# A change to a kernel

A Trainium2 kernel in raw Bass. Each change is traced through the code before it is run; then its result is given, and at the end why.

## The inputs

From the reference program:

~~~python
D_MODEL = 1024
BATCH = 1
SEQ = 256
DEPTH = 1
CHUNK = 64
ATTN_HEADS = 8
ATTN_KV_HEADS = 2
HEAD_DIM = 64
ATTN_WIDTH = ATTN_HEADS * HEAD_DIM
KV_WIDTH = ATTN_KV_HEADS * HEAD_DIM
ATTN_SCALE = HEAD_DIM ** -0.5
IDX_HEADS = 4
IDX_DIM = 64
IDX_ROPE_DIM = 32
IDX_SCALE = (IDX_HEADS ** -0.5) * (IDX_DIM ** -0.5)
IDX_TOPK_MAX = 256
QUERY_BLOCK = 128
POOL_GROUPS = 4
POOL_WINDOWS = (2, 4, 8, 16)
POOL_WIDTH = 512
POOL_GROUP_DIM = POOL_WIDTH // POOL_GROUPS
N_EXPERTS = 32
TOP_K = 4
EXPERT_DIM = D_MODEL
SWIGLU_ALPHA = 1.702
SWIGLU_LIMIT = 7.0
EXPERT_BLOCK = 256
ROPE_THETA = 10000.0
NORM_EPS = 1e-6
IN_SPLITS = (ATTN_WIDTH, KV_WIDTH, KV_WIDTH, IDX_HEADS * IDX_DIM, IDX_DIM, IDX_HEADS, POOL_WIDTH, D_MODEL, D_MODEL)
IN_WIDTH = ATTN_WIDTH + 2 * KV_WIDTH + IDX_HEADS * IDX_DIM + IDX_DIM + IDX_HEADS + POOL_WIDTH + 2 * D_MODEL
kernel_name = "hybrid_dsa_pool_moe_block"
_drawn_inputs = setup_inputs
def setup_inputs(seed: int = 0) -> dict:
    key = jax.random.key(seed)
    ks = jax.random.split(key, 24)
    L = DEPTH
    def normal(k, shape, scale):
        return jax.random.normal(k, shape, jnp.float32) * scale
    x = normal(ks[0], (BATCH, SEQ, D_MODEL), 1.0)
    offsets = jax.random.randint(ks[1], (BATCH, 1), 0, 16, dtype=jnp.int32) * CHUNK
    positions = jnp.arange(SEQ, dtype=jnp.int32)[None, :] + offsets
    return {
        "x": x,
        "positions": positions,
        "norm1_g": 1.0 + normal(ks[2], (L, D_MODEL), 0.05),
        "w_in": normal(ks[3], (L, D_MODEL, IN_WIDTH), D_MODEL ** -0.5),
        "q_norm_g": 1.0 + normal(ks[4], (L, HEAD_DIM), 0.05),
        "k_norm_g": 1.0 + normal(ks[5], (L, HEAD_DIM), 0.05),
        "idx_k_norm_g": 1.0 + normal(ks[6], (L, IDX_DIM), 0.05),
        "idx_k_norm_b": normal(ks[7], (L, IDX_DIM), 0.05),
        "w_branch_attn": normal(ks[8], (L, ATTN_WIDTH, D_MODEL), ATTN_WIDTH ** -0.5),
        "pool_mix_w": normal(ks[9], (L, POOL_GROUPS, POOL_GROUP_DIM, POOL_GROUP_DIM), POOL_GROUP_DIM ** -0.5),
        "pool_scale": 1.0 + normal(ks[10], (L, POOL_WIDTH), 0.05),
        "w_branch_pool": normal(ks[11], (L, POOL_WIDTH, D_MODEL), POOL_WIDTH ** -0.5),
        "w_out": normal(ks[12], (L, D_MODEL, D_MODEL), D_MODEL ** -0.5),
        "norm2_g": 1.0 + normal(ks[13], (L, D_MODEL), 0.05),
        "router_w": normal(ks[14], (L, D_MODEL, N_EXPERTS), D_MODEL ** -0.5),
        "router_b": normal(ks[15], (L, N_EXPERTS), 0.01),
        "w_gate_up": normal(ks[16], (L, N_EXPERTS, D_MODEL, 2 * EXPERT_DIM), D_MODEL ** -0.5),
        "b_gate_up": normal(ks[17], (L, N_EXPERTS, 2 * EXPERT_DIM), 0.02),
        "w_down": normal(ks[18], (L, N_EXPERTS, EXPERT_DIM, D_MODEL), EXPERT_DIM ** -0.5),
        "b_down": normal(ks[19], (L, N_EXPERTS, D_MODEL), 0.02),
    }
def setup_inputs(seed=0):
    import zlib
    import numpy as np
    out = dict(_drawn_inputs(seed))
    spreads = {}
    factors = {'q_norm_g': 2.762, 'b_gate_up': 5.549, 'b_down': 6.459}
    for name, (base, spread) in spreads.items():
        noise = np.random.default_rng([zlib.crc32(name.encode()), seed]).standard_normal(out[name].shape)
        drawn = base * np.exp(spread * noise) if base else spread * noise
        out[name] = __import__('jax').numpy.asarray(drawn.astype(out[name].dtype))
    for name, factor in factors.items():
        out[name] = (out[name] * factor).astype(out[name].dtype)
    return out
~~~

## The kernel

This version passes the check below. Parts that the changes do not touch are left out, as marked.

~~~python
import concourse.bass as bass
from concourse import mybir
from contextlib import ExitStack
P = 128
SEQ = 256
D = 1024
NB = SEQ // P
KC = D // P
HEADS, KV, HD = 8, 2, 64
IH, ID, IROPE = 4, 64, 32
CHUNK = 64
N_SEL = 64
GROUPS, PW = 4, 512
WINDOWS = (2, 4, 8, 16)
E, TOPK = 32, 4
T = 64
PAIRS = E // 2
BANK = 512
C_Q, C_K, C_QI, C_KI, C_POOL, C_GA, C_GP = 0, 512, 768, 1024, 1092, 1604, 2628
IN_W = 3652
EPS = 1e-6
SCALE = HD ** -0.5
IDX_SCALE = (IH ** -0.5) * (ID ** -0.5)
ALPHA, LIMIT = 1.702, 7.0
K_IDENT, K_TRI, K_ONES, K_IOTA, K_INVF = 0, 128, 256, 384, 448
K_W = 480
R_QG, R_KG, R_IG, R_IB, R_RB = 0, 64, 128, 192, 256
R_W = 288
P_G1, P_PS, P_G2 = 0, 8, 12
P_W = 20
GU_SLOTS, DN_SLOTS = 8, 2
SLOTS = GU_SLOTS + DN_SLOTS
HALVES = 12
PRE_UNITS = 24
EARLY = 5
UW = 4096
HW = 2048
NEG_MASK = -3.0e38
REPL = -3.4e38
PAD = -3.39e38
BIG_RANK = 1.0e6
TWO_PI = 6.283185307179586
MAGIC = 12582912.0
# ... lines 44 to 49 left out
def block_kernel(nc, x_d, pos_d, w_in, w_a, w_b, w_out, mix_d, router_d, w_gu, w_dn, b_dn,
                 consts_d, bands_d, rows_d, cols_d, bgu_d, out_d):
    f32, i32 = mybir.dt.float32, mybir.dt.int32
    ALU = mybir.AluOpType
    ACT = mybir.ActivationFunctionType
    AX = mybir.AxisListType.X
    ctx = ExitStack()
    with ctx:
        def sb(name, width, dt=f32, parts=P):
            return ctx.enter_context(nc.sbuf_tensor(name, [parts, width], dt))
        def sem(name):
            return ctx.enter_context(nc.semaphore(name))
        def v3(ap, a):
            return ap.rearrange("p (a n) -> p a n", a=a)
        def v4(ap, a, b):
            return ap.rearrange("p (a b n) -> p a b n", a=a, b=b)
        slot = [sb(f"slot{s}", UW) for s in range(SLOTS)]
        gu_slot = [slot[s] for s in (0, 1, 6, 7, 2, 9, 3, 8)]
        dn_slot = [slot[4], slot[5]]
        half = [slot[s // 2][:, HW * (s % 2):HW * (s % 2) + HW] for s in range(HALVES)]
        kvx_t, q_t, pool_t = slot[6][:, 0:1160], slot[6][:, 1160:2184], slot[6][:, 2184:3208]
        kidup_t, kiT_t = slot[6][:, 3208:3464], slot[6][:, 3464:3720]
        ptb, rt_t = slot[7][:, 0:3072], slot[7][:, 3072:4096]
        qT_t, attnT_t, kqT_t = (slot[8][:, 1024 * j:1024 * j + 1024] for j in range(3))
# ... lines 74 to 77 left out
        selg1 = sb("selg1", 256)
# ... lines 79 to 87 left out
        cols = sb("cols", P_W)
        bgu_t = sb("bgu", E * KC * 2)
        small = sb("small", 256)
# ... lines 91 to 96 left out
        gat_t = sb("gates", NB * E)
# ... lines 98 to 104 left out
        hT = v3(hT_t[:, :], KC)
        siga, sigp = v3(siga_t[:, :], NB), v3(sigp_t[:, :], NB)
# ... lines 107 to 111 left out
        kidup = v3(kidup_t[:, :], NB)
        score, pen = v3(rt_t[:, 0:512], NB), v3(rt_t[:, 512:1024], NB)
        attnT = v3(attnT_t, 4)
        bands = v4(bands_t, GROUPS, 3)
        mixw = v3(mixw_t[:, :], GROUPS)
        relu = v3(rel, 4)
        att = [v3(rel, HEADS), v3(xn_t[:, :], HEADS)]
        PT = [ptb[:, 0:1024].rearrange("p (k h q) -> p k h q", k=1, h=HEADS),
              ptb[:, 1024:3072].rearrange("p (k h q) -> p k h q", k=2, h=HEADS)]
        work = v3(work_t, NB)
        mixedT, pooledT = v3(kqT_t, GROUPS), v3(pooledT_t, GROUPS)
# ... lines 123 to 133 left out
        bd_sb, gatesT = dsb[0:2 * E, 512:1024], consts[0:2 * E, K_TRI:K_TRI + SEQ]
        rw = v3(selgT[:, 0:KC * E], KC)
        bank = [ctx.enter_context(nc.psum_tensor(f"bank{j}", [P, BANK], f32)) for j in range(8)]
        PAIR_BANKS = [(0, 1), (2, 3), (4, 5)]
        TB = [bank[6], bank[7]]
        SUM = [[bank[4], bank[0]], [bank[5], bank[1]]]
        GB, DB, TU, XY, SB = bank[0:2], bank[2], [bank[3], bank[6]], bank[4:6], bank[7]
        unit_in = [sem(f"unit_in{s}") for s in range(HALVES)]
        unit_used = [sem(f"unit_used{s}") for s in range(HALVES)]
        gu_in = [sem(f"gu_in{s}") for s in range(GU_SLOTS)]
        gu_used = [sem(f"gu_used{s}") for s in range(GU_SLOTS)]
        dn_in = [sem(f"dn_in{j}") for j in range(DN_SLOTS)]
        dn_used = [sem(f"dn_used{j}") for j in range(DN_SLOTS)]
        bgu_in, g2_in, turned_ready, turned_read = sem("bgu_in"), sem("g2_in"), sem("turned_ready"), sem("turned_read")
        x_in = [sem("x_in0"), sem("x_in1")]
        ident_in, cols_in, small_in, late_in = sem("ident_in"), sem("cols_in"), sem("small_in"), sem("late_in")
        rw_in, bd_in = sem("rw_in"), sem("bd_in")
        dve_step = sem("dve_step")
        xn_ready = sem("xn_ready")
        t_ready = sem("t_ready")
        t_read = [sem("t_read0"), sem("t_read1")]
        job_ready, job_read = sem("job_ready"), sem("job_read")
# ... lines 156 to 178 left out
        JOBS = ["T0", "T1", "S", "X0", "X1", "Y0", "Y1", "Y2", "Y3"]
# ... lines 180 to 191 left out
        def gu_src(e, i):
            return w_gu[bass.ds(e * D + i * 2 * P, 2 * P), :].rearrange("(p k) n -> p (k n)", k=2)
        def dn_src(e, j):
            return w_dn[bass.ds(e * D + j * 4 * P, 4 * P), :].rearrange("(p k) n -> p (k n)", k=4)
        (TJ_X, TJ_K, TJ_QI, TJ_KI, TJ_L0, TJ_L1, TJ_Q, TJ_MIX, TJ_POOL, TJ_S0, TJ_S1,
         TJ_P0, TJ_P1, TJ_O, TJ_M, TJ_H2, TJ_R, TJ_RANK) = (
            0, 4, 5, 6, 7, 9, 11, 19, 23, 13, 15, 21, 25, 29, 31, ((35, 36), (38, 40)), (37, 41), (39, 42))
        BJ_WB, BJ_WA, BJ_WO = 8, 10, 12
        def short_read(eng, n):
            eng.wait_ge(t_read[0], (n + 1) // 2)
            eng.wait_ge(t_read[1], n // 2)
        LAST_OF_BRANCH = {17: 2 * (BJ_WB + NB), 19: 2 * (BJ_WA + NB), 23: 2 * (BJ_WO + NB)}
        block = ctx.enter_context(nc.Block())
        @block.sync
        def _(sp):
            sp.dma_start(x[:, 0, :], x_d[0:P, :]).then_inc(x_in[0], 16)
            def unit_free(u):
                if u < 16 and u % 2 == 1:
                    sp.wait_ge(job_ready, u + 1)
                elif u in LAST_OF_BRANCH:
                    sp.wait_ge(job_ready, LAST_OF_BRANCH[u])
                else:
                    sp.wait_ge(unit_used[u % HALVES], u // HALVES + 1 if u % 2 == 0 else 1)
            def pre_unit(u):
                s = u % HALVES
                if u >= HALVES:
                    unit_free(u - HALVES)
                src, w = pre_unit_src(u)
                k = 4 if u < 16 else 2
                sp.dma_start(v3(half[s][:, 0:w], k), src).then_inc(unit_in[s], 16)
            def load_gu(i, e):
                sp.dma_start(gu_slot[i][:, :], gu_src(e, i % 4)).then_inc(gu_in[i], 16)
            def load_dn(j, e):
                sp.dma_start(dn_slot[j][:, :], dn_src(e, j)).then_inc(dn_in[j], 16)
            def halves_used(s):
                for u in (2 * s, 2 * s + 1):
                    unit_free(HALVES + u)
            pre_unit(0)
            sp.dma_start(x[:, 1, :], x_d[P:2 * P, :]).then_inc(x_in[1], 16)
            for u in range(1, PRE_UNITS):
                pre_unit(u)
            for j in range(DN_SLOTS):
                sp.sem_inc(dn_in[j], 16)
            for s in range(2):
                halves_used(s)
                load_gu(s, 0)
            sp.wait_ge(t_ready, TJ_O + 2)
            load_gu(2, 0)
            load_gu(3, 0)
            halves_used(2)
            load_gu(4, 1)
            sp.wait_ge(job_ready, 2 * (BJ_WB + NB))
            load_gu(5, 1)
            halves_used(3)
            load_gu(6, 1)
            sp.wait_ge(job_ready, 2 * (BJ_WA + NB))
            load_gu(7, 1)
            for j in range(DN_SLOTS):
                halves_used(4 + j)
                load_dn(j, 0)
            def gates_a(expert, used, first=0, end=4):
                for i in range(first, end):
# ... lines 254 to 303 left out
        def _(pool_e):
# ... lines 305 to 312 left out
            for k in range(2):
                for m in range(2):
                    pool_e.dma_start(g2_t[64 * m:64 * m + 64, k:KC:2],
                                     cols_d[k:P:2, P_G2 + m:P_G2 + KC:2], allow_slow_non_contiguous=True).then_inc(g2_in, 16)
            pool_e.wait_ge(t_ready, TJ_M + 4)
            for h in range(2):
                pool_e.dma_start(bd_sb[E * h:E * h + E, :], b_dn[:, 512 * h:512 * h + 512]).then_inc(bd_in, 16)
            pool_e.wait_ge(merged_ready, NB)
            pool_e.dma_start(rw, router_d.rearrange("(k p) e -> p k e", p=P)).then_inc(rw_in, 16)
        @block.scalar
        def _(act):
# ... lines 324 to 338 left out
            def job(j, dst):
                for b in range(NB):
                    act.wait_ge(job_ready, 2 * j + b + 1)
                    n = groups[j][1]
                    src = bank[PAIR_BANKS[j % 3][b]][:, 0:n]
                    nc.scalar.activation(dst[:, b, :], src, ACT.Copy, scale=small[:, 128 + b:129 + b]).then_inc(job_read, 1)
            def gate_job(j, dst, half):
                for b in range(NB):
                    act.wait_ge(job_ready, 2 * j + b + 1)
                    src = bank[PAIR_BANKS[j % 3][b]][:, :]
                    nc.scalar.activation(dst[:, b, half * 512:half * 512 + 512], src, ACT.Sigmoid,
                                         scale=small[:, 128 + b:129 + b]).then_inc(job_read, 1)
            def tcopy(j, dst, n=BANK, func=ACT.Copy):
                act.wait_ge(t_ready, j + 1)
                src = TB[j % 2][:, 0:n]
                if len(dst.shape) == 3:
                    src = v3(src, dst.shape[1])
                if len(dst.shape) == 4:
                    src = v4(src, dst.shape[1], dst.shape[2])
                nc.scalar.activation(dst, src, func).then_inc(t_read[j % 2], 1)
# ... lines 359 to 362 left out
            root(140, 16, 3)
            job(3, pool)
            tcopy(TJ_K, kT.rearrange("p k (b t) -> p b k t", b=NB))
            tcopy(TJ_QI, qiT.rearrange("p k (b t) -> p b k t", b=NB))
            tcopy(TJ_KI, kiT_t[:, :], SEQ)
            for par in range(2):
                tcopy(TJ_L0 + par, relu[:, par::2, 0:P], 2 * P, ACT.Relu)
            act.wait_ge(relu_used, 1)
            for par in range(2):
                tcopy(TJ_L1 + par, relu[:, par::2, :], BANK, ACT.Relu)
            gate_job(4, siga, 0)
            for b in range(NB):
                tcopy(TJ_Q + b, qT[:, :, b * P:b * P + P])
            gate_job(5, siga, 1)
            for b in range(NB):
                act.wait_ge(att_masked, b + 1)
                for h in range(HEADS):
# ... lines 380 to 382 left out
                if b == 0:
                    for j in range(2):
                        tcopy(TJ_MIX + j, mixedT[:, 2 * j:2 * j + 2, :])
            gate_job(6, sigp, 0)
            tcopy(TJ_P0, PT[0][:, 0, 0:4, :])
            tcopy(TJ_P1, PT[1][:, 0, 0:4, :])
            tcopy(TJ_P1 + 2, PT[1][:, 1, 0:4, :])
            gate_job(7, sigp, 1)
            for b in range(NB):
                tcopy(TJ_O + b, attnT[:, :, b * P:b * P + P])
            for j in (0, 2):
# ... lines 394 to 439 left out
                nc.scalar.activation(x[:, b, 0:512], SUM[b][0][:, :], ACT.Copy).then_inc(out_ready[0], 1)
        @block.vector
        def _(dve):
            steps = [0]
            def step(ins):
                steps[0] += 1
                ins.then_inc(dve_step, 1)
                dve.wait_ge(dve_step, steps[0])
            V = nc.vector
# ... lines 449 to 534 left out
            scaled(q4, HEADS, 140, rows[:, R_QG:R_QG + HD])
            rope(q4, [q4], HEADS, 32, 1).then_inc(roped, 1)
            dve.wait_ge(roped, 4)
            for b in range(NB):
                nk = P * (b + 1)
                short_read(dve, (TJ_L0, TJ_L1)[b] + 2)
                step(V.tensor_scalar(score[:, b, 0:nk], relu[:, 0, 0:nk], wi3[:, b, 0:1], None, ALU.mult))
# ... lines 542 to 549 left out
                top = small[:, 196:204]
                src = score[:, b, 0:nk]
                for r in range(N_SEL // 8):
                    step(V.max(out=top, in_=src))
                    step(V.match_replace(out=work[:, b, 0:nk], in_to_replace=top, in_values=src, imm_value=REPL))
                    src = work[:, b, 0:nk]
                step(V.tensor_scalar(pen[:, b, 0:nk], work[:, b, 0:nk], -3.395e38, -1.0e30, ALU.is_gt, ALU.mult))
            for b in range(NB):
                nk = P * (b + 1)
                per = BANK // nk
                first = TJ_S0 if b == 0 else TJ_S1
                if b == 1:
                    dve.wait_ge(t_ready, TJ_X + 4)
                for j in range(HEADS // per):
                    dve.wait_ge(t_ready, first + j + 1)
                    h0 = 4 * (j // 2) + j % 2 if b == 1 else j
                    V.scalar_tensor_tensor(out=att[b][:, h0:h0 + 2 * per - 1:2, :], in0=v3(TB[(first + j) % 2][:, :], per),
                                           scalar=SCALE, in1=pen[:, b, 0:nk].unsqueeze(1).to_broadcast([P, per, nk]),
                                           op0=ALU.mult, op1=ALU.add).then_inc(t_read[(first + j) % 2], 1)
                short_read(dve, first + HEADS // per)
                mx = small[:, 156 + 8 * b:164 + 8 * b]
                step(V.tensor_reduce(out=mx, in_=att[b], op=ALU.max, axis=AX))
                V.tensor_scalar(mx, mx, -1.0, None, ALU.mult).then_inc(att_masked, 1)
            for b in range(NB):
                nk = P * (b + 1)
                sums = small[:, 172 + 8 * b:180 + 8 * b]
                dve.wait_ge(att_exp, 8 * (b + 1))
                step(V.reciprocal(sums, sums))
                V.tensor_tensor(att[b], att[b], sums.unsqueeze(2).to_broadcast([P, HEADS, nk]), ALU.mult).then_inc(prob_ready, 1)
            def tcopy(j, dst):
                dve.wait_ge(t_ready, j + 1)
                V.tensor_copy(dst, v3(TB[j % 2][:, :], 4)).then_inc(t_read[j % 2], 1)
            def take_pooled(j):
                dve.wait_ge(t_ready, TJ_POOL + j + 1)
                V.tensor_tensor(pooledT[:, 2 * j:2 * j + 2, :], v3(TB[(TJ_POOL + j) % 2][:, :], 2),
                                cols[:, P_PS + 2 * j:P_PS + 2 * j + 2].unsqueeze(2).to_broadcast([P, 2, SEQ]),
                                ALU.mult).then_inc(t_read[(TJ_POOL + j) % 2], 1)
            tcopy(TJ_P0 + 1, PT[0][:, 0, 4:8, :])
            for j in range(2):
                take_pooled(j)
            tcopy(TJ_P1 + 1, PT[1][:, 0, 4:8, :])
            tcopy(TJ_P1 + 3, PT[1][:, 1, 4:8, :])
            dve.wait_ge(job_read, 16)
            def gated(j0, b, gate):
                j = j0 + b
                for h in range(2):
                    dve.wait_ge(job_ready, 2 * j + 1 + h)
                    V.tensor_tensor(gate[:, b, 512 * h:512 * h + 512], bank[PAIR_BANKS[j % 3][h]][:, :],
                                    gate[:, b, 512 * h:512 * h + 512], ALU.mult).then_inc(job_read, 1)
            for b in range(NB):
                gated(BJ_WB, b, sigp)
# ... lines 601 to 614 left out
            def residual(b, h):
                j = BJ_WO + b
                dve.wait_ge(job_ready, 2 * j + 1 + h)
                V.tensor_tensor(x[:, b, 512 * h:512 * h + 512], bank[PAIR_BANKS[j % 3][h]][:, :],
                                x[:, b, 512 * h:512 * h + 512], ALU.add).then_inc(job_read, 1)
                dve.wait_ge(job_read, 2 * j + 1 + h)
                dve.sem_inc(x2_ready, 1)
# ... lines 622 to 762 left out
        def _(pe):
            MM = nc.tensor.matmul
# ... lines 765 to 778 left out
                    ins = nc.tensor.transpose(dst[:, k * P:k * P + P], s, ident)
                ins.then_inc(t_ready, 1)
            def unit(u):
                s = u % HALVES
                pe.wait_ge(unit_in[s], 16 * (u // HALVES + 1))
                return half[s]
            def free_unit(u, ins):
                ins.then_inc(unit_used[u % HALVES], 1)
            def free_banks(j):
                if j >= 3:
                    pe.wait_ge(job_read, 2 * (j - 2))
            def projection(j, between=None, under={}):
                free_banks(j)
                n = groups[j][1]
                for half in range(2):
                    u = 2 * j + half
                    w = v3(unit(u)[:, 0:4 * n], 4)
                    for b in range(NB):
                        for k in range(4):
                            kc = 4 * half + k
                            for call in under.get(8 * half + 4 * b + k, ()):
                                call()
                            ins = MM(bank[PAIR_BANKS[j % 3][b]][:, 0:n], hT[:, kc, b * P:b * P + P], w[:, k, :],
                                     start=kc == 0, stop=kc == KC - 1)
                            if between is not None and (half, b, k) == (0, 0, 1):
                                between()
                        if between is not None and (half, b) == (0, 0):
                            short_read(pe, TJ_X + 4)
                        if half == 0 and b == 1:
                            free_unit(u, ins)
                        if half == 1:
                            ins.then_inc(job_ready, 1)
            def branch(b, j0, u0, nk, lhs, between=()):
                j = j0 + b
                free_banks(j)
                for k in range(nk):
                    for at, call in between:
                        if k == at:
                            call()
                    u = u0 + k // 2
                    w = v3(unit(u)[:, :], 2)
                    for h in range(2):
                        ins = MM(bank[PAIR_BANKS[j % 3][h]][:, :], lhs[:, k, b * P:b * P + P], w[:, k % 2, 512 * h:512 * h + 512],
                                 start=k == 0, stop=k == nk - 1)
                        if k == nk - 1:
                            ins.then_inc(job_ready, 1)
                    if b == NB - 1 and k % 2 == 1 and k < nk - 1:
                        free_unit(u, ins)
            pe.wait_ge(ident_in, 16)
            def turn_x(b):
                pe.wait_ge(x_in[b], 16)
                for g in range(2):
# ... lines 831 to 852 left out
            def index_scores(b):
                short_read(pe, TJ_KI + 1)
                nk = P * (b + 1)
                j = (TJ_L0, TJ_L1)[b]
                dst = [t_job(j + par) for par in range(2)]
                for i in range(2):
                    for par in range(2):
                        r = 64 * par
                        ins = MM(dst[par][:, i * nk:i * nk + nk], qiT[r:r + 64, i, b * P:b * P + P], kiT_t[r:r + 64, 0:nk],
                                 start=True, stop=True)
                        if i == 1:
                            ins.then_inc(t_ready, 1)
            def turn_q(b):
                pe.wait_ge(roped, 4)
                transposes(TJ_Q + b, [qq[:, b, P * g:P * g + P] for g in range(4)])
            def scores(b, pair):
                short_read(pe, TJ_Q + 2)
                nk = P * (b + 1)
                per = BANK // nk
                j = (TJ_S0, TJ_S1)[b] + 2 * pair
                dst = [t_job(j + par) for par in range(2)]
                for i in range(per):
                    for par in range(2):
                        h = 4 * pair + par + 2 * i
                        r = 64 * par
                        ins = MM(dst[par][:, i * nk:i * nk + nk], qT[r:r + 64, h // 2, b * P:b * P + P], kT[r:r + 64, h // 4, 0:nk],
                                 start=True, stop=True)
                        if i == per - 1:
                            ins.then_inc(t_ready, 1)
            def turn_probs(b, kb, g):
                pe.wait_ge(prob_ready, b + 1)
                transposes((TJ_P0, TJ_P1)[b] + 2 * kb + g,
                           [att[b][:, 4 * g + i, kb * P:kb * P + P] for i in range(4)])
            def mix(j):
                pe.wait_ge(late_in, 32)
                pe.wait_ge(job_read, 8)
                dst = t_job(TJ_MIX + j)
                for i in range(2):
                    g = 2 * j + i
                    MM(dst[:, i * SEQ:i * SEQ + P], pool[:, 0, g * P:g * P + P], bands[:, g, 0, :], start=True, stop=True)
                    MM(dst[:, i * SEQ + P:(i + 1) * SEQ], pool[:, 0, g * P:g * P + P], bands[:, g, 1, :], start=True, stop=False)
                    ins = MM(dst[:, i * SEQ + P:(i + 1) * SEQ], pool[:, 1, g * P:g * P + P], bands[:, g, 2, :], start=False, stop=True)
                ins.then_inc(t_ready, 1)
            def pooled(j):
                short_read(pe, TJ_MIX + 2)
                dst = t_job(TJ_POOL + j)
                for i in range(2):
                    g = 2 * j + i
                    ins = MM(dst[:, i * SEQ:(i + 1) * SEQ], mixw[:, g, :], mixedT[:, g, :], start=True, stop=True)
                ins.then_inc(t_ready, 1)
            def attended(b):
                short_read(pe, TJ_P1 + 4)
                dst = t_job(TJ_O + b)
                for kv in range(KV):
                    for par in range(2):
                        for kb in range(b + 1):
                            h0 = 4 * kv + par
                            ins = MM(dst[64 * par:64 * par + 64, kv * 2 * P:(kv + 1) * 2 * P],
                                     kvqi[:, kb, P + 64 * kv:P + 64 * kv + 64], PT[b][:, kb, h0:h0 + 3:2, :],
                                     start=kb == 0, stop=kb == b)
                ins.then_inc(t_ready, 1)
            projection(4, under={2: [turn_k], 4: [turn_qi], 6: [turn_ki], 9: [lambda: index_scores(0)],
                                 12: [lambda: index_scores(1)]})
            projection(5, under={4: [lambda: turn_q(0)], 6: [lambda: turn_q(1)], 13: [lambda: scores(0, 0)]})
            projection(6, under={1: [lambda: scores(1, 0)], 4: [lambda: scores(1, 1)], 6: [lambda: mix(0)],
                                 8: [lambda: mix(1)]})
            projection(7, under={1: [lambda: turn_probs(0, 0, 0)], 3: [lambda: turn_probs(0, 0, 1)],
                                 5: [lambda: pooled(0)], 7: [lambda: pooled(1)],
                                 9: [lambda: turn_probs(1, 0, 0)], 11: [lambda: turn_probs(1, 0, 1)],
                                 13: [lambda: turn_probs(1, 1, 0)], 15: [lambda: turn_probs(1, 1, 1)]})
            short_read(pe, TJ_POOL + 2)
            branch(0, BJ_WB, 16, 4, pooledT, ((2, lambda: attended(0)), (3, lambda: attended(1))))
            branch(1, BJ_WB, 16, 4, pooledT)
            short_read(pe, TJ_O + 2)
            branch(0, BJ_WA, 18, 4, attnT)
            def turn_merged(b):
# ... lines 929 to 977 left out
            for h in range(2):
                for k in range(KC):
# ... lines 980 to 985 left out
                    if h == 1 and k == 6:
                        ranks(0)
                    u = 20 + k // 2
                    ins = MM(bank[PAIR_BANKS[(BJ_WO + 1) % 3][h]][:, :], hT[:, k, P:2 * P],
                             v3(unit(u)[:, :], 2)[:, k % 2, 512 * h:512 * h + 512], start=k == 0, stop=k == KC - 1)
                    if k == KC - 1:
                        ins.then_inc(job_ready, 1)
# ... lines 993 to 1168 left out
def kernel(**inputs):
# ... lines 1170 to 1176 left out
    cols = np.concatenate([a["norm1_g"].reshape(KC, P).T, a["pool_scale"].reshape(GROUPS, P).T,
                           a["norm2_g"].reshape(KC, P).T], axis=1)
# ... lines 1179 to 1189 left out
    args = [nc.dram_tensor(k, v.shape, mb.dt.from_np(v.dtype), kind="ExternalInput").ap() for k, v in arrays.items()]
    out = nc.dram_tensor("out_dram", (SEQ, D), mb.dt.float32, kind="ExternalOutput").ap()
# ... lines 1192 to 1195 left out
~~~

## The check

Each version is built for the chip and then run in the instruction-level simulator with its race detector on. The run must end, and the outputs must be finite and agree with the reference within bounds. A version can fail by a data race, a semaphore race, a deadlock, NaN or inf, wrong values, a read of memory that it has not written, or a refusal by the build. The simulator fills memory that was never written with NaN and refuses most reads of bytes that still belong to an earlier tile.

## Change 1, to the kernel above

~~~diff
--- before.py
+++ after.py
@@ -64,8 +64,8 @@
         def v4(ap, a, b):
             return ap.rearrange("p (a b n) -> p a b n", a=a, b=b)
         slot = [sb(f"slot{s}", UW) for s in range(SLOTS)]
-        gu_slot = [slot[s] for s in (0, 1, 6, 7, 2, 9, 3, 8)]
-        dn_slot = [slot[4], slot[5]]
+        gu_slot = [slot[s] for s in (0, 1, 6, 7, 3, 9, 4, 8)]
+        dn_slot = [slot[5], slot[2]]
         half = [slot[s // 2][:, HW * (s % 2):HW * (s % 2) + HW] for s in range(HALVES)]
         kvx_t, q_t, pool_t = slot[6][:, 0:1160], slot[6][:, 1160:2184], slot[6][:, 2184:3208]
         kidup_t, kiT_t = slot[6][:, 3208:3464], slot[6][:, 3464:3720]
@@ -112,6 +112,10 @@
         kidup = v3(kidup_t[:, :], NB)
         score, pen = v3(rt_t[:, 0:512], NB), v3(rt_t[:, 512:1024], NB)
         attnT = v3(attnT_t, 4)
+        s1, s2, s3, s4 = (v3(t, 4) for t in (ptb[:, 0:512], ptb[:, 512:1024], attnT_t[:, 0:512], attnT_t[:, 512:1024]))
+        a11, a12, a21, a22 = hT[:, 0:4, 0:P], hT[:, 4:8, 0:P], hT[:, 0:4, P:2 * P], hT[:, 4:8, P:2 * P]
+        gate_w = [[half[8], half[10], half[9], half[11]], [half[0], half[2], half[1], half[3]]]
+        t1_t, t2_t = half[4], half[5]
         bands = v4(bands_t, GROUPS, 3)
         mixw = v3(mixw_t[:, :], GROUPS)
         relu = v3(rel, 4)
@@ -134,18 +138,23 @@
         bd_sb, gatesT = dsb[0:2 * E, 512:1024], consts[0:2 * E, K_TRI:K_TRI + SEQ]
         rw = v3(selgT[:, 0:KC * E], KC)
         bank = [ctx.enter_context(nc.psum_tensor(f"bank{j}", [P, BANK], f32)) for j in range(8)]
-        PAIR_BANKS = [(0, 1), (2, 3), (4, 5)]
+        PAIR = [(0, 1), (2, 3), (4, 5), (0, 1), (4, 5), (0, 1), (2, 3), (4, 5), (0, 1), (2, 3)]
+        GATE_BANKS = [[bank[j] for j in (2, 3, 4, 5)], [bank[j] for j in (0, 1, 2, 3)]]
         TB = [bank[6], bank[7]]
         SUM = [[bank[4], bank[0]], [bank[5], bank[1]]]
         GB, DB, TU, XY, SB = bank[0:2], bank[2], [bank[3], bank[6]], bank[4:6], bank[7]
         unit_in = [sem(f"unit_in{s}") for s in range(HALVES)]
         unit_used = [sem(f"unit_used{s}") for s in range(HALVES)]
+        sums_ready, part_ready = sem("sums_ready"), [sem("part_ready0"), sem("part_ready1")]
+        prod_done, prod_read = sem("prod_done"), sem("prod_read")
+        p1_copied, gate_done = sem("p1_copied"), sem("gate_done")
         gu_in = [sem(f"gu_in{s}") for s in range(GU_SLOTS)]
         gu_used = [sem(f"gu_used{s}") for s in range(GU_SLOTS)]
         dn_in = [sem(f"dn_in{j}") for j in range(DN_SLOTS)]
         dn_used = [sem(f"dn_used{j}") for j in range(DN_SLOTS)]
         bgu_in, g2_in, turned_ready, turned_read = sem("bgu_in"), sem("g2_in"), sem("turned_ready"), sem("turned_read")
         x_in = [sem("x_in0"), sem("x_in1")]
+        filled = sem("filled")
         ident_in, cols_in, small_in, late_in = sem("ident_in"), sem("cols_in"), sem("small_in"), sem("late_in")
         rw_in, bd_in = sem("rw_in"), sem("bd_in")
         dve_step = sem("dve_step")
@@ -195,27 +204,38 @@
             return w_dn[bass.ds(e * D + j * 4 * P, 4 * P), :].rearrange("(p k) n -> p (k n)", k=4)
         (TJ_X, TJ_K, TJ_QI, TJ_KI, TJ_L0, TJ_L1, TJ_Q, TJ_MIX, TJ_POOL, TJ_S0, TJ_S1,
          TJ_P0, TJ_P1, TJ_O, TJ_M, TJ_H2, TJ_R, TJ_RANK) = (
-            0, 4, 5, 6, 7, 9, 11, 19, 23, 13, 15, 21, 25, 29, 31, ((35, 36), (38, 40)), (37, 41), (39, 42))
-        BJ_WB, BJ_WA, BJ_WO = 8, 10, 12
+            0, 4, 5, 6, 7, 9, 11, 19, 21, 13, 15, 23, 25, 29, 31, ((35, 36), (38, 40)), (37, 41), (39, 42))
+        BJ_WB, BJ_WA, BJ_WO = 4, 6, 8
         def short_read(eng, n):
             eng.wait_ge(t_read[0], (n + 1) // 2)
             eng.wait_ge(t_read[1], n // 2)
+        def half_of(u):
+            return u if u < HALVES else (0, 1, 2, 3, 6, 7, 8, 9, 10, 11, 4, 5)[u - HALVES]
+        N_PROD, N_SUM = 7, 7
         LAST_OF_BRANCH = {17: 2 * (BJ_WB + NB), 19: 2 * (BJ_WA + NB), 23: 2 * (BJ_WO + NB)}
         block = ctx.enter_context(nc.Block())
         @block.sync
         def _(sp):
             sp.dma_start(x[:, 0, :], x_d[0:P, :]).then_inc(x_in[0], 16)
             def unit_free(u):
-                if u < 16 and u % 2 == 1:
+                if u < 8 and u % 2 == 1:
                     sp.wait_ge(job_ready, u + 1)
+                elif u < 8:
+                    sp.wait_ge(unit_used[u], 1)
+                elif u < 16:
+                    sp.wait_ge(prod_done, N_PROD * (u // 4 - 1))
                 elif u in LAST_OF_BRANCH:
                     sp.wait_ge(job_ready, LAST_OF_BRANCH[u])
                 else:
-                    sp.wait_ge(unit_used[u % HALVES], u // HALVES + 1 if u % 2 == 0 else 1)
+                    sp.wait_ge(unit_used[half_of(u)], 2 if u in (16, 22) else 1)
             def pre_unit(u):
-                s = u % HALVES
-                if u >= HALVES:
-                    unit_free(u - HALVES)
+                s = half_of(u)
+                if u >= 22:
+                    sp.wait_ge(prod_done, N_PROD + 3)
+                    if u == 23:
+                        sp.wait_ge(part_ready[1], 16)
+                elif u >= HALVES:
+                    unit_free(s)
                 src, w = pre_unit_src(u)
                 k = 4 if u < 16 else 2
                 sp.dma_start(v3(half[s][:, 0:w], k), src).then_inc(unit_in[s], 16)
@@ -223,9 +243,9 @@
                 sp.dma_start(gu_slot[i][:, :], gu_src(e, i % 4)).then_inc(gu_in[i], 16)
             def load_dn(j, e):
                 sp.dma_start(dn_slot[j][:, :], dn_src(e, j)).then_inc(dn_in[j], 16)
-            def halves_used(s):
-                for u in (2 * s, 2 * s + 1):
-                    unit_free(HALVES + u)
+            def units_used(u):
+                for i in range(2):
+                    unit_free(u + i)
             pre_unit(0)
             sp.dma_start(x[:, 1, :], x_d[P:2 * P, :]).then_inc(x_in[1], 16)
             for u in range(1, PRE_UNITS):
@@ -233,21 +253,21 @@
             for j in range(DN_SLOTS):
                 sp.sem_inc(dn_in[j], 16)
             for s in range(2):
-                halves_used(s)
+                units_used(12 + 2 * s)
                 load_gu(s, 0)
             sp.wait_ge(t_ready, TJ_O + 2)
             load_gu(2, 0)
             load_gu(3, 0)
-            halves_used(2)
+            units_used(16)
             load_gu(4, 1)
             sp.wait_ge(job_ready, 2 * (BJ_WB + NB))
             load_gu(5, 1)
-            halves_used(3)
+            units_used(18)
             load_gu(6, 1)
             sp.wait_ge(job_ready, 2 * (BJ_WA + NB))
             load_gu(7, 1)
             for j in range(DN_SLOTS):
-                halves_used(4 + j)
+                units_used(20 + 2 * j)
                 load_dn(j, 0)
             def gates_a(expert, used, first=0, end=4):
                 for i in range(first, end):
@@ -314,6 +334,24 @@
                 for m in range(2):
                     pool_e.dma_start(g2_t[64 * m:64 * m + 64, k:KC:2],
                                      cols_d[k:P:2, P_G2 + m:P_G2 + KC:2], allow_slow_non_contiguous=True).then_inc(g2_in, 16)
+            w11, w12, w21, w22 = gate_w[1]
+            parts = [0]
+            def part(out, a, b):
+                for c in range(0, HW, 512):
+                    parts[0] += 1
+                    nc.gpsimd.tensor_tensor(out[:, c:c + 512], a[:, c:c + 512], b[:, c:c + 512], ALU.subtract).then_inc(part_ready[1], 1)
+                pool_e.wait_ge(part_ready[1], parts[0])
+            pool_e.wait_ge(prod_done, 3)
+            pool_e.wait_ge(part_ready[0], 4)
+            pool_e.wait_ge(unit_in[0], 32)
+            pool_e.wait_ge(unit_in[2], 32)
+            part(t1_t, w12, w11)
+            pool_e.wait_ge(unit_in[3], 32)
+            part(t2_t, w22, t1_t)
+            part(w12, w22, w12)
+            pool_e.wait_ge(unit_in[1], 32)
+            pool_e.wait_ge(prod_done, N_PROD + 1)
+            part(w11, w21, t2_t)
             pool_e.wait_ge(t_ready, TJ_M + 4)
             for h in range(2):
                 pool_e.dma_start(bd_sb[E * h:E * h + E, :], b_dn[:, 512 * h:512 * h + 512]).then_inc(bd_in, 16)
@@ -340,14 +378,15 @@
                 for b in range(NB):
                     act.wait_ge(job_ready, 2 * j + b + 1)
                     n = groups[j][1]
-                    src = bank[PAIR_BANKS[j % 3][b]][:, 0:n]
+                    src = bank[PAIR[j][b]][:, 0:n]
                     nc.scalar.activation(dst[:, b, :], src, ACT.Copy, scale=small[:, 128 + b:129 + b]).then_inc(job_read, 1)
-            def gate_job(j, dst, half):
-                for b in range(NB):
-                    act.wait_ge(job_ready, 2 * j + b + 1)
-                    src = bank[PAIR_BANKS[j % 3][b]][:, :]
-                    nc.scalar.activation(dst[:, b, half * 512:half * 512 + 512], src, ACT.Sigmoid,
-                                         scale=small[:, 128 + b:129 + b]).then_inc(job_read, 1)
+            def copy_p1(g, gate):
+                act.wait_ge(prod_done, N_PROD * g + 1)
+                nc.scalar.activation(gate[:, 0, 0:512], GATE_BANKS[g][0][:, :], ACT.Copy).then_inc(p1_copied, 1)
+            def gate_rest(g, gate, b, half, count):
+                act.wait_ge(prod_read, N_SUM * g + count)
+                t = gate[:, b, 512 * half:512 * half + 512]
+                nc.scalar.activation(t, t, ACT.Sigmoid, scale=small[:, 128 + b:129 + b]).then_inc(gate_done, 1)
             def tcopy(j, dst, n=BANK, func=ACT.Copy):
                 act.wait_ge(t_ready, j + 1)
                 src = TB[j % 2][:, 0:n]
@@ -363,6 +402,7 @@
             root(140, 16, 3)
             job(3, pool)
             tcopy(TJ_K, kT.rearrange("p k (b t) -> p b k t", b=NB))
+            copy_p1(0, siga)
             tcopy(TJ_QI, qiT.rearrange("p k (b t) -> p b k t", b=NB))
             tcopy(TJ_KI, kiT_t[:, :], SEQ)
             for par in range(2):
@@ -370,10 +410,13 @@
             act.wait_ge(relu_used, 1)
             for par in range(2):
                 tcopy(TJ_L1 + par, relu[:, par::2, :], BANK, ACT.Relu)
-            gate_job(4, siga, 0)
             for b in range(NB):
                 tcopy(TJ_Q + b, qT[:, :, b * P:b * P + P])
-            gate_job(5, siga, 1)
+            gate_rest(0, siga, 0, 0, 4)
+            gate_rest(0, siga, 0, 1, 5)
+            gate_rest(0, siga, 1, 1, 6)
+            gate_rest(0, siga, 1, 0, 7)
+            copy_p1(1, sigp)
             for b in range(NB):
                 act.wait_ge(att_masked, b + 1)
                 for h in range(HEADS):
@@ -383,11 +426,13 @@
                 if b == 0:
                     for j in range(2):
                         tcopy(TJ_MIX + j, mixedT[:, 2 * j:2 * j + 2, :])
-            gate_job(6, sigp, 0)
+            gate_rest(1, sigp, 0, 0, 4)
             tcopy(TJ_P0, PT[0][:, 0, 0:4, :])
+            gate_rest(1, sigp, 0, 1, 5)
+            gate_rest(1, sigp, 1, 1, 6)
             tcopy(TJ_P1, PT[1][:, 0, 0:4, :])
+            gate_rest(1, sigp, 1, 0, 7)
             tcopy(TJ_P1 + 2, PT[1][:, 1, 0:4, :])
-            gate_job(7, sigp, 1)
             for b in range(NB):
                 tcopy(TJ_O + b, attnT[:, :, b * P:b * P + P])
             for j in (0, 2):
@@ -440,6 +485,7 @@
                 nc.scalar.activation(x[:, b, 0:512], SUM[b][0][:, :], ACT.Copy).then_inc(out_ready[0], 1)
         @block.vector
         def _(dve):
+            nc.vector.memset(selg1[:, :], 0.0).then_inc(filled, 1)
             steps = [0]
             def step(ins):
                 steps[0] += 1
@@ -535,6 +581,38 @@
             scaled(q4, HEADS, 140, rows[:, R_QG:R_QG + HD])
             rope(q4, [q4], HEADS, 32, 1).then_inc(roped, 1)
             dve.wait_ge(roped, 4)
+            V.tensor_tensor(s1, a21, a22, ALU.add).then_inc(sums_ready, 1)
+            V.tensor_tensor(s3, a11, a21, ALU.subtract).then_inc(sums_ready, 1)
+            dve.wait_ge(sums_ready, 2)
+            V.tensor_tensor(s2, s1, a11, ALU.subtract).then_inc(sums_ready, 1)
+            dve.wait_ge(sums_ready, 3)
+            V.tensor_tensor(s4, a12, s2, ALU.subtract).then_inc(sums_ready, 1)
+            w11, w12, w21, w22 = gate_w[0]
+            dve.wait_ge(job_ready, 6)
+            dve.wait_ge(unit_in[8], 16)
+            dve.wait_ge(unit_in[10], 16)
+            V.tensor_tensor(t1_t, w12, w11, ALU.subtract).then_inc(part_ready[0], 1)
+            dve.wait_ge(unit_in[11], 16)
+            dve.wait_ge(part_ready[0], 1)
+            V.tensor_tensor(t2_t, w22, t1_t, ALU.subtract).then_inc(part_ready[0], 1)
+            V.tensor_tensor(w12, w22, w12, ALU.subtract).then_inc(part_ready[0], 1)
+            dve.wait_ge(unit_in[9], 16)
+            dve.wait_ge(prod_done, 1)
+            dve.wait_ge(part_ready[0], 3)
+            V.tensor_tensor(w11, w21, t2_t, ALU.subtract).then_inc(part_ready[0], 1)
+            def gate_sum(g, *which):
+                b0, b1, b2, b3 = (t[:, :] for t in GATE_BANKS[g])
+                gate = (siga, sigp)[g]
+                c11, c12, c21, c22 = gate[:, 0, 0:512], gate[:, 0, 512:1024], gate[:, 1, 0:512], gate[:, 1, 512:1024]
+                for i in which:
+                    product, out, a, b = [(2, c21, b1, c11), (3, c22, b2, c21), (4, c21, b3, c21), (5, c11, b0, c11),
+                                          (6, c12, b1, c22), (6, c22, b3, c22), (7, c21, b2, c21)][i]
+                    dve.wait_ge(prod_done, N_PROD * g + product)
+                    if i == 0:
+                        dve.wait_ge(p1_copied, g + 1)
+                    else:
+                        dve.wait_ge(prod_read, N_SUM * g + i)
+                    V.tensor_tensor(out, a, b, ALU.add).then_inc(prod_read, 1)
             for b in range(NB):
                 nk = P * (b + 1)
                 short_read(dve, (TJ_L0, TJ_L1)[b] + 2)
@@ -550,10 +628,16 @@
                 top = small[:, 196:204]
                 src = score[:, b, 0:nk]
                 for r in range(N_SEL // 8):
+                    if (b, r) == (1, 4):
+                        gate_sum(0, 2)
                     step(V.max(out=top, in_=src))
                     step(V.match_replace(out=work[:, b, 0:nk], in_to_replace=top, in_values=src, imm_value=REPL))
                     src = work[:, b, 0:nk]
                 step(V.tensor_scalar(pen[:, b, 0:nk], work[:, b, 0:nk], -3.395e38, -1.0e30, ALU.is_gt, ALU.mult))
+                if b == 0:
+                    gate_sum(0, 0, 1)
+                else:
+                    gate_sum(0, 3, 4, 5, 6)
             for b in range(NB):
                 nk = P * (b + 1)
                 per = BANK // nk
@@ -566,35 +650,42 @@
                     V.scalar_tensor_tensor(out=att[b][:, h0:h0 + 2 * per - 1:2, :], in0=v3(TB[(first + j) % 2][:, :], per),
                                            scalar=SCALE, in1=pen[:, b, 0:nk].unsqueeze(1).to_broadcast([P, per, nk]),
                                            op0=ALU.mult, op1=ALU.add).then_inc(t_read[(first + j) % 2], 1)
+                    if (b, j) == (1, 1):
+                        gate_sum(1, 0)
                 short_read(dve, first + HEADS // per)
                 mx = small[:, 156 + 8 * b:164 + 8 * b]
                 step(V.tensor_reduce(out=mx, in_=att[b], op=ALU.max, axis=AX))
                 V.tensor_scalar(mx, mx, -1.0, None, ALU.mult).then_inc(att_masked, 1)
+            def take_pooled(j):
+                dve.wait_ge(t_ready, TJ_POOL + j + 1)
+                V.tensor_tensor(pooledT[:, 2 * j:2 * j + 2, :], v3(TB[(TJ_POOL + j) % 2][:, :], 2),
+                                cols[:, P_PS + 2 * j:P_PS + 2 * j + 2].unsqueeze(2).to_broadcast([P, 2, SEQ]),
+                                ALU.mult).then_inc(t_read[(TJ_POOL + j) % 2], 1)
+            gate_sum(1, 1)
             for b in range(NB):
                 nk = P * (b + 1)
                 sums = small[:, 172 + 8 * b:180 + 8 * b]
                 dve.wait_ge(att_exp, 8 * (b + 1))
                 step(V.reciprocal(sums, sums))
                 V.tensor_tensor(att[b], att[b], sums.unsqueeze(2).to_broadcast([P, HEADS, nk]), ALU.mult).then_inc(prob_ready, 1)
+                if b == 0:
+                    gate_sum(1, 2)
+                    for j in range(2):
+                        take_pooled(j)
             def tcopy(j, dst):
                 dve.wait_ge(t_ready, j + 1)
                 V.tensor_copy(dst, v3(TB[j % 2][:, :], 4)).then_inc(t_read[j % 2], 1)
-            def take_pooled(j):
-                dve.wait_ge(t_ready, TJ_POOL + j + 1)
-                V.tensor_tensor(pooledT[:, 2 * j:2 * j + 2, :], v3(TB[(TJ_POOL + j) % 2][:, :], 2),
-                                cols[:, P_PS + 2 * j:P_PS + 2 * j + 2].unsqueeze(2).to_broadcast([P, 2, SEQ]),
-                                ALU.mult).then_inc(t_read[(TJ_POOL + j) % 2], 1)
+            gate_sum(1, 3, 4, 5)
             tcopy(TJ_P0 + 1, PT[0][:, 0, 4:8, :])
-            for j in range(2):
-                take_pooled(j)
+            gate_sum(1, 6)
             tcopy(TJ_P1 + 1, PT[1][:, 0, 4:8, :])
             tcopy(TJ_P1 + 3, PT[1][:, 1, 4:8, :])
-            dve.wait_ge(job_read, 16)
+            dve.wait_ge(gate_done, 8)
             def gated(j0, b, gate):
                 j = j0 + b
                 for h in range(2):
                     dve.wait_ge(job_ready, 2 * j + 1 + h)
-                    V.tensor_tensor(gate[:, b, 512 * h:512 * h + 512], bank[PAIR_BANKS[j % 3][h]][:, :],
+                    V.tensor_tensor(gate[:, b, 512 * h:512 * h + 512], bank[PAIR[j][h]][:, :],
                                     gate[:, b, 512 * h:512 * h + 512], ALU.mult).then_inc(job_read, 1)
             for b in range(NB):
                 gated(BJ_WB, b, sigp)
@@ -615,7 +706,7 @@
             def residual(b, h):
                 j = BJ_WO + b
                 dve.wait_ge(job_ready, 2 * j + 1 + h)
-                V.tensor_tensor(x[:, b, 512 * h:512 * h + 512], bank[PAIR_BANKS[j % 3][h]][:, :],
+                V.tensor_tensor(x[:, b, 512 * h:512 * h + 512], bank[PAIR[j][h]][:, :],
                                 x[:, b, 512 * h:512 * h + 512], ALU.add).then_inc(job_read, 1)
                 dve.wait_ge(job_read, 2 * j + 1 + h)
                 dve.sem_inc(x2_ready, 1)
@@ -779,13 +870,19 @@
                     ins = nc.tensor.transpose(dst[:, k * P:k * P + P], s, ident)
                 ins.then_inc(t_ready, 1)
             def unit(u):
-                s = u % HALVES
+                s = half_of(u)
                 pe.wait_ge(unit_in[s], 16 * (u // HALVES + 1))
                 return half[s]
             def free_unit(u, ins):
-                ins.then_inc(unit_used[u % HALVES], 1)
+                ins.then_inc(unit_used[half_of(u)], 1)
             def free_banks(j):
-                if j >= 3:
+                if j == BJ_WB:
+                    pe.wait_ge(prod_read, N_SUM)
+                elif j == BJ_WB + 1:
+                    pe.wait_ge(prod_read, N_SUM + 5)
+                elif j == BJ_WA:
+                    pe.wait_ge(prod_read, 2 * N_SUM)
+                elif j >= 3:
                     pe.wait_ge(job_read, 2 * (j - 2))
             def projection(j, between=None, under={}):
                 free_banks(j)
@@ -798,7 +895,7 @@
                             kc = 4 * half + k
                             for call in under.get(8 * half + 4 * b + k, ()):
                                 call()
-                            ins = MM(bank[PAIR_BANKS[j % 3][b]][:, 0:n], hT[:, kc, b * P:b * P + P], w[:, k, :],
+                            ins = MM(bank[PAIR[j][b]][:, 0:n], hT[:, kc, b * P:b * P + P], w[:, k, :],
                                      start=kc == 0, stop=kc == KC - 1)
                             if between is not None and (half, b, k) == (0, 0, 1):
                                 between()
@@ -818,12 +915,15 @@
                     u = u0 + k // 2
                     w = v3(unit(u)[:, :], 2)
                     for h in range(2):
-                        ins = MM(bank[PAIR_BANKS[j % 3][h]][:, :], lhs[:, k, b * P:b * P + P], w[:, k % 2, 512 * h:512 * h + 512],
+                        ins = MM(bank[PAIR[j][h]][:, :], lhs[:, k, b * P:b * P + P], w[:, k % 2, 512 * h:512 * h + 512],
                                  start=k == 0, stop=k == nk - 1)
                         if k == nk - 1:
                             ins.then_inc(job_ready, 1)
                     if b == NB - 1 and k % 2 == 1 and k < nk - 1:
                         free_unit(u, ins)
+            pe.wait_ge(filled, 1)
+            for _ in range(5):
+                MM(bank[5][:, 0:256], selg1[:, 0:P], selg1[:, :], start=True, stop=True)
             pe.wait_ge(ident_in, 16)
             def turn_x(b):
                 pe.wait_ge(x_in[b], 16)
@@ -911,18 +1011,54 @@
                                      kvqi[:, kb, P + 64 * kv:P + 64 * kv + 64], PT[b][:, kb, h0:h0 + 3:2, :],
                                      start=kb == 0, stop=kb == b)
                 ins.then_inc(t_ready, 1)
-            projection(4, under={2: [turn_k], 4: [turn_qi], 6: [turn_ki], 9: [lambda: index_scores(0)],
-                                 12: [lambda: index_scores(1)]})
-            projection(5, under={4: [lambda: turn_q(0)], 6: [lambda: turn_q(1)], 13: [lambda: scores(0, 0)]})
-            projection(6, under={1: [lambda: scores(1, 0)], 4: [lambda: scores(1, 1)], 6: [lambda: mix(0)],
-                                 8: [lambda: mix(1)]})
-            projection(7, under={1: [lambda: turn_probs(0, 0, 0)], 3: [lambda: turn_probs(0, 0, 1)],
-                                 5: [lambda: pooled(0)], 7: [lambda: pooled(1)],
-                                 9: [lambda: turn_probs(1, 0, 0)], 11: [lambda: turn_probs(1, 0, 1)],
-                                 13: [lambda: turn_probs(1, 1, 0)], 15: [lambda: turn_probs(1, 1, 1)]})
+            def gates(g, under):
+                b0, b1, b2, b3 = GATE_BANKS[g]
+                w11, w12, w21, w22 = (v3(w, 4) for w in gate_w[g])
+                t1, t2 = v3(t1_t, 4), v3(t2_t, 4)
+                t3, t4 = w12, w11
+                n = (1, 4)[g]
+                def product(i, acc, lhs, rhs):
+                    for k in range(4):
+                        for call in under.get(4 * i + k, ()):
+                            call()
+                        ins = MM(acc[:, :], lhs[:, k, :], rhs[:, k, :], start=k == 0, stop=k == 3)
+                    ins.then_inc(prod_done, 1)
+                unit(8 + 4 * g)
+                if g == 0:
+                    pe.wait_ge(job_read, 4)
+                else:
+                    pe.wait_ge(job_read, 8)
+                product(0, b0, a11, w11)
+                pe.wait_ge(sums_ready, 4)
+                pe.wait_ge(part_ready[g], 2 * n)
+                product(1, b1, s2, t2)
+                if g == 0:
+                    pe.wait_ge(job_read, 6)
+                else:
+                    pe.wait_ge(prod_read, 4)
+                product(2, b2, s1, t1)
+                pe.wait_ge(part_ready[g], 3 * n)
+                if g == 1:
+                    pe.wait_ge(prod_read, 5)
+                product(3, b3, s3, t3)
+                unit(9 + 4 * g)
+                pe.wait_ge(p1_copied, g + 1)
+                product(4, b0, a12, w21)
+                unit(11 + 4 * g)
+                pe.wait_ge(prod_read, N_SUM * g + 1)
+                product(5, b1, s4, w22)
+                pe.wait_ge(part_ready[g], 4 * n)
+                pe.wait_ge(prod_read, N_SUM * g + 2)
+                product(6, b2, a22, t4)
+            gates(0, {2: [turn_k], 4: [turn_qi], 6: [turn_ki], 9: [lambda: index_scores(0)], 12: [lambda: index_scores(1)],
+                      18: [lambda: turn_q(0)], 20: [lambda: turn_q(1)]})
+            gates(1, {3: [lambda: scores(0, 0)], 7: [lambda: scores(1, 0)], 10: [lambda: scores(1, 1)],
+                      12: [lambda: mix(0)], 14: [lambda: mix(1)], 16: [lambda: pooled(0)], 18: [lambda: pooled(1)],
+                      22: [lambda: turn_probs(0, 0, 0)], 24: [lambda: turn_probs(0, 0, 1)], 26: [lambda: turn_probs(1, 0, 0)]})
             short_read(pe, TJ_POOL + 2)
-            branch(0, BJ_WB, 16, 4, pooledT, ((2, lambda: attended(0)), (3, lambda: attended(1))))
-            branch(1, BJ_WB, 16, 4, pooledT)
+            branch(0, BJ_WB, 16, 4, pooledT, ((1, lambda: turn_probs(1, 0, 1)), (2, lambda: turn_probs(1, 1, 0)),
+                                              (3, lambda: turn_probs(1, 1, 1))))
+            branch(1, BJ_WB, 16, 4, pooledT, ((1, lambda: attended(0)), (2, lambda: attended(1))))
             short_read(pe, TJ_O + 2)
             branch(0, BJ_WA, 18, 4, attnT)
             def turn_merged(b):
@@ -986,7 +1122,7 @@
                     if h == 1 and k == 6:
                         ranks(0)
                     u = 20 + k // 2
-                    ins = MM(bank[PAIR_BANKS[(BJ_WO + 1) % 3][h]][:, :], hT[:, k, P:2 * P],
+                    ins = MM(bank[PAIR[BJ_WO + 1][h]][:, :], hT[:, k, P:2 * P],
                              v3(unit(u)[:, :], 2)[:, k % 2, 512 * h:512 * h + 512], start=k == 0, stop=k == KC - 1)
                     if k == KC - 1:
                         ins.then_inc(job_ready, 1)
~~~

### Trace

1. The diff, in order.
- Slots: `gu_slot` becomes (0,1,6,7,3,9,4,8) and `dn_slot` becomes 5,2.
- New views: `s1..s4` on `ptb[0:1024]` and `attnT_t`; `a11..a22` on hT; `gate_w`; `t1_t,t2_t` = halves 4,5.
- `PAIR` replaces `PAIR_BANKS`, `GATE_BANKS` is added, and so are the semaphores `sums_ready, part_ready, prod_done, prod_read, p1_copied, gate_done, filled`.
- Jobs: POOL is 21, P0 is 23, and BJ_* are 4, 6, 8. `half_of` moves units 16-23.
- SP gets new waits. Pool gets four `part` calls. ACT gets `copy_p1` and `gate_rest`. DVE gets a memset, sums, parts and `gate_sum`, and `take_pooled` moves earlier. PE gets five warm-up matmuls, and `gates` replaces projections 4-7.

2. Algebra. Products: P1=a11·w11, P6=s2·t2, P5=s1·t1, P7=s3·t3, P2=a12·w21, P3=s4·w22, P4=a22·(w21−t2). The sums run:
- i0: c21=P6+P1.
- i1: c22=P5+c21.
- i2: c21 += P7.
- i3: c11 += P2.
- i4: c12=P3+c22.
- i5: c22 += P7.
- i6: c21 += P4.

These are the Winograd results: c12=P1+P6+P5+P3, c22=P1+P6+P5+P7, c21=P1+P6+P7+P4. The sign of t4 is reversed, which matches the addition in i6. `gate_w[0]` = halves 8,10,9,11, and units 8,9 are the K halves of the first column half, so w12=10 and w21=9 are right. Gate 1 uses units 12-15 in halves 0-3 the same way.

3. Does each sum see its product? i0 asks prod_done 2 (P6) and `p1_copied`. i1 asks 3, i2 asks 4, i3 asks 5, i4 and i5 ask 6, i6 asks 7. Each later sum also waits `prod_read` for the previous one, so DVE read-after-write is covered. `gate_rest` counts 4,5,6,7 match c11,c12,c22,c21. c22 is sigmoided only after i5, hence after i4 read it. One PSUM operand per addition is legal.

4. PSUM reuse inside a gate. Product 4 rewrites b0 after `p1_copied`. Product 5 rewrites b1 after prod_read +1 (i0). Product 6 rewrites b2 after +2 (i1). b3 is written once. Gate 0 uses banks 2-5: job 1 is released by job_read 4, job 2 by 6. Gate 1 uses banks 0,1 after job_read 8; bank 2 after prod_read 4 (i3 read it); bank 3 after 5 (i4 read it). Every rewrite has its wait.

5. Banks of the branches. Job 4 takes 4,5 after prod_read 7. Job 5 takes 0,1 after 12, and i3 and i4 are counts 11 and 12. Job 6 takes 2,3 after 14. Job 7 takes 4,5 after job_read 10, which is jobs 0-3 (8) plus two reads of job 4. Job 8 asks 12. The pairs equal the old j%3 pairs for WB, WA and WO.

6. Weight halves. Could DVE write t1 over unit 4 or 5 too soon? `dve.wait_ge(job_ready, 6)` puts it after job 2. In place, w12 is rewritten after part_ready 1. w11 is rewritten after prod_done 1 and part 3. Pool overwrites t1,t2 only after prod_done 3 and part_ready[0] 4, and it reads units 12-15 under unit_in 32. Its w11 write waits prod_done 8. Four chunks per part give 4,8,12,16, matching n=4 on PE. Each Pool core works on its own partitions, and each part waits anyway.

7. Reloads. Units 12-15 go to halves 0-3 under the old jobs' releases. Units 16,17 go to halves 6,7. Units 18-21 go to halves 8-11 after prod_done 7, and product 6 follows part_ready[0] 4, so the DVE reads are over. Unit 22 goes to half 4 at prod_done 10, which is after P5 read t1. Unit 23 goes to half 5 with part_ready[1] 16 in addition. Units 12-15 are released at prod_done 14 for slots 0,1. `unit_used[6]` and `[4]` reach 2 because units 6 and 4 were freed once by projections; 8,10,11 reach 1 since `gates` frees nothing. The `free_unit` lines of the last output branch are not printed. Slots 3,4,5,2 match units 16-17, 18-19, 20-21, 22-23.

8. Do s1..s4 survive? PT[0] is `ptb[0:1024]`, the bytes of s1,s2. Its first write follows turn_probs(0,0,0) at index 22, after products 1 and 2. attnT is written after `attended`, past product 5. The Trainium skill states that matmuls complete in program order, so those t_ready counts cover the reads. The DVE sums read hT after `roped` 4, behind projections that waited for the hT copies.

9. Deadlock, gate 0. DVE reaches t1 and t2 without the later transposes, so product 1 starts. index_scores(0) at 9 feeds ACT, then DVE b=0, then `relu_used` (its increment is not printed) and i0,i1. i1 needs prod_done 3, finished without DVE's sums. turn_q(0) at 18 needs the L1 copies, whose `relu_used` belongs to b=0. Product 5 needs i0, product 6 needs i1. i2..i6 follow, and ACT's four `gate_rest` then finish.

10. Deadlock, gate 1.
- `copy_p1(1)` needs prod_done 8: scores(0,0) at index 3 needs only the Q copies.
- gate_sum(1,0), after S1's second read, needs prod_done 9; scores(1,0) is at 7.
- scores(1,1) needs jobs 15,16 read, which came before that sum.
- mix needs 17,18 read. pooled needs MIX copied after the b=0 exponentials.
- take_pooled follows prob 0 and i2 (prod_done 11).
- turn_probs(0,0,0), job 23, needs 21 read. Job 25 at 26 needs 23 read by ACT, which first needs prod_read 11, i3; that needs prod_done 12 only.
- i4 and i5 need prod_done 13, finished at index 23.
- DVE copies 24, then i6 needs 14; product 6 holds jobs 24 and 25, both satisfiable.
- Jobs 26,27,28 in branch 0 need 24,25,26 read, each reachable. attended waits 29.

The chain closes without a cycle.

11. Job numbering: calls issue 13..18, 19,20, 21,22, 23..28, 29,30 in that order, so TB parity and `short_read` stay consistent. `gate_done` 8 follows job(3) on ACT, replacing job_read 16.

12. Does take_pooled now write early over live bytes? It precedes turn_probs(0), which reads att[0] in `rel`. The definitions of `pooledT_t`, `rel`, `work_t` and `siga_t` are left out; nothing printed makes them overlap. `siga` and `sigp` are likewise written earlier than before. This stays open and is not counted as a fault.

13. Warm-up: memset of all of selg1 precedes `filled`; bank 5 is then rewritten by job 2 with start=True on the same engine.

14. Weighing: no printed line shows a fault. The riskiest access is Pool's overwrite of t1,t2, closed by `pool_e.wait_ge(prod_done, 3)` and `pool_e.wait_ge(part_ready[0], 4)`. What remains is unseen aliasing, where a data race would be the likeliest result. A pass is expected.

Verdict before the run: it passes the check (chance of passing: 77 in 100).

### Result

The version passed the check. It also gave the right result on a Trainium2 chip.

## Why change 1 passed

A near version failed with a data race:

~~~text
RaceCondition: Single-core race (core 0)
WRITE(slot2) without proper synchronization with prior op READ(slot2) which is Pool instruction #28, but this WRITE is only synchronized with Pool instructions through #23. The current op is SDMA packets on HWDGE queue of SP (qSPDynamicHW) engines 0,1,2,3,4,5,6,7,8,9,10,11,12,13,14,15 (#25 on engine 0).
Prior Instruction I-396 :  PL TensorTensor wait:S[prod_done]>=8 out=[dt.float32@slot0_set:[[4096, 128], [1, 512]]] in=[dt.float32@slot0_set+2048:[[4096, 128], [1, 512]], dt.float32@slot2_set+2048:[[4096, 128], [1, 512]]] op=AluOpType.subtract  update:S[part_ready1]++1
[cut]
~~~

From that version to this one:

~~~diff
--- before.py
+++ after.py
@@ -233,4 +233,6 @@
                 if u >= 22:
                     sp.wait_ge(prod_done, N_PROD + 3)
+                    if u == 23:
+                        sp.wait_ge(part_ready[1], 16)
                 elif u >= HALVES:
                     unit_free(s)
~~~

The easiest place to break was the reload of `t2_t`, which is `half[5]`, the upper half of slot 2. Its last reader is Pool: `part(w11, w21, t2_t)`, four 512-column subtractions issued after `pool_e.wait_ge(prod_done, N_PROD + 1)`. Unit 23 is loaded into that same half by SP.

`prod_done` at `N_PROD + 3` = 10 shows only that PE has finished products 0 to 2 of gate 1. Product 1 waits for `part_ready[g], 2 * n` = 8, not 16, and product 2 adds no wait on Pool, so nothing in that chain covers Pool's fourth part. The Pool reads and the DMA then have no order between them.

The near version ran with exactly that wait alone. Its message names a WRITE to slot2 by SP's queue against Pool #28, a TensorTensor reading `slot2_set+2048` and `slot0_set+2048`, waiting `prod_done` >= 8: the first chunk of that fourth part. The two lines added, `if u == 23:` and `sp.wait_ge(part_ready[1], 16)`, wait for all 16 chunk increments (four parts of four). Unit 22 needs no such line: Pool's last read of `t1_t` is in the second part, which product 1's wait for 8 covers, and PE's last read is product 2.

The rule comes from the code and the message: a load may overwrite a buffer that other compute engines read only after the engine that issues the load has waited, directly or through a count that covers them, for those reads to complete.

The trace in hindsight. The forecast was right. Step 7 decided it: unit 23 goes to half 5 "with part_ready[1] 16 in addition", though the step does not say that Pool's fourth part is the reader being protected; step 6 names that part's wait on prod_done 8. Step 14 ranks the opposite hazard, Pool's own overwrite of t1 and t2, as the riskiest.

The counts of step 3 hold: the list in `gate_sum` reads 2, 3, 4, 5, 6, 6, 7. 

Steps 7, 9 and 12 rested partly on left-out lines. The pass settles, in the simulator, the aliasing doubt of step 12 and the possible cycles of steps 9 and 10.

To carry over. When a change reuses a scratch buffer as a load target, list every engine that still reads it and check that the load waits on each one's completion count; a count from one engine covers another only as far as that engine waited for it.
